# A change to a kernel

A Trainium2 kernel in raw Bass. Each change is traced through the code before it is run; then its result is given, and at the end why.

## The inputs

From the reference program:

~~~python
D_MODEL = 1024
BATCH = 1
SEQ = 128
DEPTH = 1
DEC_BATCH = 1
DEC_SEQ = 256
PAST_LEN = 128
GRID_W = 64
D_CONV = 512
CONV_W = 3
N_GLA_HEADS = 4
HEAD_DK = 128
HEAD_DV = 128
D_GLA_K = N_GLA_HEADS * HEAD_DK
D_GLA_V = N_GLA_HEADS * HEAD_DV
GLA_RANK = 16
GLA_GATE_NORM = 16.0
GLA_CHUNK = 64
N_EXPERTS = 64
TOP_K = 8
D_EXPERT = 256
D_SHARED = 256
ROUTED_SCALE = 2.5
EPS = 1e-6
SPLIT_SIZES = (D_CONV, D_CONV, D_CONV, D_GLA_K, D_GLA_K, D_GLA_V, D_GLA_V, GLA_RANK, GLA_RANK, D_MODEL, D_MODEL)
D_IN_PROJ = sum(SPLIT_SIZES)
kernel_name = "hybrid_diffusion_conv_gla_moe_step"
_drawn_inputs = setup_inputs
def setup_inputs(seed: int = 0) -> dict:
    key = jax.random.key(seed)
    ks = jax.random.split(key, 32)
    nrm = lambda i, shape, s: jax.random.normal(ks[i], shape, jnp.float32) * s
    L = DEPTH
    return {
        "x_prompt": nrm(0, (BATCH, SEQ, D_MODEL), 1.0),
        "x_sample": nrm(1, (DEC_BATCH, DEC_SEQ, D_MODEL), 1.0),
        "state_gla": nrm(2, (DEC_BATCH, DEPTH, 2, N_GLA_HEADS, HEAD_DK, HEAD_DV), 0.5),
        "c": nrm(3, (DEC_BATCH, D_MODEL), 1.0),
        "c_ctx": nrm(4, (D_MODEL,), 1.0),
        "w_mod": nrm(5, (L, D_MODEL, 6 * D_MODEL), 0.5 * D_MODEL ** -0.5),
        "b_mod": nrm(6, (L, 6 * D_MODEL), 0.02),
        "norm1_w": 1.0 + nrm(7, (L, D_MODEL), 0.02),
        "w_in": nrm(8, (L, D_MODEL, D_IN_PROJ), D_MODEL ** -0.5),
        "conv_w": nrm(9, (L, CONV_W, D_CONV), CONV_W ** -0.5),
        "conv_b": nrm(10, (L, D_CONV), 0.02),
        "w_decay": nrm(11, (L, 2, GLA_RANK, D_GLA_K), GLA_RANK ** -0.5),
        "b_decay": nrm(12, (L, 2, D_GLA_K), 0.1),
        "gla_norm_w": 1.0 + nrm(13, (L, N_GLA_HEADS, HEAD_DV), 0.02),
        "w_br_conv": nrm(14, (L, D_CONV, D_MODEL), D_CONV ** -0.5),
        "w_br_gla": nrm(15, (L, D_GLA_V, D_MODEL), D_GLA_V ** -0.5),
        "w_out": nrm(16, (L, D_MODEL, D_MODEL), D_MODEL ** -0.5),
        "norm2_w": 1.0 + nrm(17, (L, D_MODEL), 0.02),
        "w_router": nrm(18, (L, D_MODEL, N_EXPERTS), D_MODEL ** -0.5),
        "b_router": nrm(19, (L, N_EXPERTS), 0.01),
        "w_gate_e": nrm(20, (L, N_EXPERTS, D_MODEL, D_EXPERT), D_MODEL ** -0.5),
        "w_up_e": nrm(21, (L, N_EXPERTS, D_MODEL, D_EXPERT), D_MODEL ** -0.5),
        "w_down_e": nrm(22, (L, N_EXPERTS, D_EXPERT, D_MODEL), D_EXPERT ** -0.5),
        "w_gate_s": nrm(23, (L, D_MODEL, D_SHARED), D_MODEL ** -0.5),
        "w_up_s": nrm(24, (L, D_MODEL, D_SHARED), D_MODEL ** -0.5),
        "w_down_s": nrm(25, (L, D_SHARED, D_MODEL), D_SHARED ** -0.5),
        "final_norm_w": 1.0 + nrm(26, (D_MODEL,), 0.02),
    }
def setup_inputs(seed=0):
    import zlib
    import numpy as np
    out = dict(_drawn_inputs(seed))
    spreads = {}
    factors = {'state_gla': 7.984,
     'conv_b': 21.588,
     'gla_norm_w': 17.115,
     'final_norm_w': 21.423,
     'norm2_w': 4.194}
    for name, (base, spread) in spreads.items():
        noise = np.random.default_rng([zlib.crc32(name.encode()), seed]).standard_normal(out[name].shape)
        drawn = base * np.exp(spread * noise) if base else spread * noise
        out[name] = __import__('jax').numpy.asarray(drawn.astype(out[name].dtype))
    for name, factor in factors.items():
        out[name] = (out[name] * factor).astype(out[name].dtype)
    return out
~~~

## The kernel

This version passes the check below. Parts that the changes do not touch are left out, as marked.

~~~python
from contextlib import ExitStack
import concourse.bass as bass
from concourse import mybir
F32 = mybir.dt.float32
BF16 = mybir.dt.bfloat16
I32 = mybir.dt.int32
U8 = mybir.dt.uint8
ALU = mybir.AluOpType
ACT = mybir.ActivationFunctionType
AX = mybir.AxisListType
P = 128
D = 1024
KT = D // P
# ... lines 14 to 16 left out
NT = TOK // P
# ... lines 18 to 23 left out
CHUNK = 64
# ... lines 25 to 27 left out
NE = 64
# ... lines 29 to 34 left out
C_GBC = C_LR + 2 * RANK
C_GBG = C_GBC + D
UNITS = 5
# ... lines 38 to 51 stand in the diff
SCAN = {0: [0, 1, 2, 3, 4, 5], 1: [1, 0, 5, 4, 3, 2]}
LAST = {0: CHUNK - 1, 1: 0}
MID = {0: CHUNK // 2 - 1, 1: CHUNK // 2}
# ... lines 55 to 71 left out
def plan_jobs():
# ... lines 73 to 96 left out
    jobs += [("sgu", 0)] + [("hT", NT - 1, i) for i in range(2)] + [("r", NT - 1)]
    jobs += [("cnt",), ("pos",)]
    jobs += [("order",), ("sgu", 1), ("sgu", 2), ("ranks",)]
# ... lines 100 to 102 left out
def program(nc, x_prompt, x_sample, state_gla, c, c_ctx, w_mod, b_mod, norm1_w, w_in, conv_w, conv_b,
# ... lines 104 to 111 left out
    early, late = jobs.index(("go", CT - 1)) + 1, jobs.index(("sgu", 0))
# ... lines 113 to 118 left out
    rows_dram = nc.dram_tensor("expert_rows", [TOK * TOPK, D], F32).ap()
    with ExitStack() as ctx:
        def sem(name):
            return ctx.enter_context(nc.semaphore(name))
        SIZE = 53200
        arena = ctx.enter_context(nc.sbuf_tensor("arena", [P, SIZE], F32))
        banks = [ctx.enter_context(nc.psum_tensor(f"bank{i}", [P, 512], F32)) for i in range(8)]
        top = [0]
        def take(n):
            a = top[0]
            top[0] += n
            assert top[0] <= SIZE, (top[0], SIZE)
            return a
        def at(a, *shape):
            n = 1
            for s in shape:
                n *= s
            v = arena[:, a:a + n]
            if len(shape) == 2:
                return v.rearrange("p (a b) -> p a b", b=shape[1])
            if len(shape) == 3:
                return v.rearrange("p (a b c) -> p a b c", b=shape[1], c=shape[2])
            if len(shape) == 4:
                return v.rearrange("p (a b c d) -> p a b c d", b=shape[1], c=shape[2], d=shape[3])
            return v
        a_ring = take(UNITS * UNIT)
        ring = at(a_ring, UNITS, UNIT)
# ... lines 146 to 173 left out
        take(4 * 3 * UNIT - top[0])
        expert_w = at(0, NXS, 3 * UNIT)
# ... lines 176 to 191 left out
        assert top[0] == NXS * 3 * UNIT
# ... lines 193 to 207 left out
        scores, biased, rest, chosen, rank = (score_tile(n) for n in range(5))
        top8 = at(a_x + 3 * NE * 5, NT, 8)
        weight_sum = at(a_x + 3 * NE * 5 + 24, NT)
        key_row = at(a_x + 3584, NE)
        key_col = at(a_x + 3648, 1)
# ... lines 213 to 227 left out
        mask = [arena[:, a:a + TOK // 4].bitcast(U8) for a in (take(TOK // 4), take(TOK // 4))]
# ... lines 229 to 247 left out
        assert a_z + 1792 <= top[0]
        iota_i = at(take(P), P).bitcast(I32)
        iota1 = iota_i.bitcast(F32)
        part_i = at(take(1), 1).bitcast(I32)
        part_f = at(take(1), 1)
        far = at(take(2), 2)
        most_f = at(take(1), 1)
        most_i = at(take(1), 1).bitcast(I32)
        tok_far = at(take(2 * NT), 2, NT)
        a_before = take(64)
        before = arena[:, a_before:top[0]].bitcast(BF16)
        ones_b = arena[:, take(64):top[0]].bitcast(BF16)
        downward = at(a_before, P)
        chosen_b = arena[:, take(96):top[0]].bitcast(BF16).rearrange("p (t e) -> p t e", t=NT)
        ident = at(take(P), P)
        ones = at(take(P), P)
        stat = at(take(16), 16)
        stat2 = at(take(16), 16)
        sem_names = ("cond_in cond_zeroed lr_spread shared_in chosen_ready perm_ready order_ready vals_ready tokens_ready moe_done norm_w_in rows_in routed_ready final_sq final_sqrt final_ready mean_ready low_summed ssil_ready state_done out_done zeroed scale_ready norm2_in small_in x_in state_in wd_in lr_in mod_b_in router_in x_again_in "
# ... lines 267 to 271 left out
        S = {n: sem(n) for n in sem_names}
# ... lines 273 to 275 left out
        def bank(job):
            return banks[bank_of[job]]
        def full(eng, job):
            eng.wait_ge(bank_full[bank_of[job]], turn_of[job] + 1)
        def last_in(b):
            return [j for j in jobs if bank_of[j] == b][-1]
        def drained(eng, job):
            eng.wait_ge(bank_free[bank_of[job]], turn_of[job] + 1)
# ... lines 284 to 316 left out
        rows_all = arena[:, 0:NT * TOPK * D].rearrange("p (t k d) -> p t k d", t=NT, k=TOPK)
        low_rows_in = [sem(f"low_rows_in{t}") for t in range(NT)]
        high_rows_in = [sem(f"high_rows_in{t}") for t in range(NT)]
        ex_names = ("picked onehot_done tab_done rows_ready rows_seen xtr_done xT_a xT_b gu_done sil_done act_done "
                    "actp_done actT_done y_done y_a y_b").split()
        X = []
        for n in range(2):
            d = {k: sem(f"{k}_{n}") for k in ex_names}
            for k, m in (("w_gu", NXS), ("w_dn", NXS), ("gathered", 2), ("scattered", 2)):
                d[k] = [sem(f"{k}{i}_{n}") for i in range(m)]
            X.append(d)
        spill_ready = sem("spill_ready")
        experts = [(i, rank) for i, quad in enumerate(QUADS) for rank, off, width in quad]
        slot_of = {rank: j % NXS for j, (i, rank) in enumerate(experts)}
        turn_at = {rank: j // NXS + 1 for j, (i, rank) in enumerate(experts)}
        def tiles(quad):
            if len(quad) == 1:
# ... lines 334 to 343 stand in the diff
            eng.wait_ge(S["tokens_ready"], 1)
            most = eng.value_load(most_i[0:1, 0:1], min_val=0, max_val=TOK)
            for c in range(TOK // ROWS):
                with eng.If(most > ROWS * c):
                    body(eng, X[1], c)
        def pick(pool, b, s, e):
            return pool.tensor_copy(qv[:, b, s], vals[:, :, bass.ds(e, 1), :].rearrange("p t e v -> p t (e v)"))
        def mark(dve, b, s, off, width, falling=False):
            numbers = downward[:, P - width:P] if falling else iota1[:, 0:width]
            return dve.tensor_tensor(onehot[:, b, :, off:off + width],
                                     numbers.unsqueeze(1).to_broadcast([P, NT, width]),
                                     qv[:, b, s, :, 0:1].to_broadcast([P, NT, width]), ALU.is_equal)
        def table(pe, b, s, off, width):
            for t in range(NT):
                ins = pe.matmul(banks[7][off:off + width, 0:4], onehot[:, b, t, off:off + width], qv[:, b, s, t, :],
                                start=(t == 0), stop=(t == NT - 1))
            return ins
        def row_numbers(dve, b):
            dve.tensor_tensor(rows_i[:, b, :], banks[7][:, 1:3], far, ALU.add)
# ... lines 363 to 369 left out
        def scatter_rows(pool, x, g, b):
            pool.sem_inc(x["rows_seen"], 1)
            pool.indirect_dma_start(out=rows_dram,
                                    out_offset=bass.IndirectOffsetOnAxis(ap=rows_i[:, g, 1:2], axis=0),
                                    in_=y_e[b], in_offset=None,
                                    bounds_check=bound["scatter"], oob_is_err=False).then_inc(x["scattered"][b], 16)
# ... lines 376 to 383 left out
        def gate_up(pe, bank, parts):
            for k in range(KT):
                for off, width, u in parts:
                    w = expert_w[:, u, 0:2 * UNIT].rearrange("p (m k f) -> p m k f", m=2, f=DE)
                    ins = pe.matmul(bank[off:off + width, :], x_T[:, k, off:off + width], w[:, :, k, :],
# ... lines 389 to 403 left out
        def down(pe, parts):
            for k in range(2):
                for i in range(2):
                    for off, width, u in parts:
                        w = expert_w[:, u, 2 * UNIT:3 * UNIT].rearrange("p (k n) -> p k n", k=2)
                        ins = pe.matmul(banks[5 + i][off:off + width, :], actT_e[:, P * k + off:P * k + off + width],
# ... lines 410 to 412 left out
            return dve.tensor_scalar(y_e[b][:, 0:512], banks[5][:, :], wt[:, g:g + 1], None, ALU.mult)
        def weighted_b(act, b, g):
            return act.activation(y_e[b][:, 512:1024], banks[6][:, :], ACT.Copy, scale=wt[:, g:g + 1])
# ... lines 416 to 427 stand in the diff
            bound["scatter"] = pool.to_reg(TOK * TOPK - 1)
            pool.wait_ge(S["order_ready"], 1)
            pool.wait_ge(S["vals_ready"], 1)
            def prepare(i):
                if i >= 2:
                    pool.wait_ge(x["tab_done"], i - 1)
                for s, (rank, off, width) in enumerate(QUADS[i]):
                    e = pool.value_load(order_i[0:1, rank:rank + 1], min_val=0, max_val=NE - 1)
# ... lines 436 to 453 left out
            for i in range(NQ):
                if i:
                    scatter(i - 1)
                if i + 2 < NQ:
                    prepare(i + 2)
                    gather(i + 2)
            scatter(NQ - 1)
            for b in range(2):
                pool.wait_ge(x["scattered"][b], 16 * (NQ // 2))
            spill(pool, pool_spill)
            pool.sem_inc(S["moe_done"], 1)
        def pe_experts(pe, x):
            def look_up(i):
                if i == 0:
                    drained(pe, last_in(7))
# ... lines 469 to 471 left out
                for s, (rank, off, width) in enumerate(QUADS[i]):
                    ins = table(pe, i % 2, s, off, width)
# ... lines 474 to 484 left out
        def pe_loop(pe, x, look_up, transpose_x):
            for i, quad in enumerate(QUADS):
                parts = [(off, width, slot_of[rank]) for off, width, rank in tiles(quad)]
                for rank, off, width in quad:
                    pe.wait_ge(x["w_gu"][slot_of[rank]], 32 * turn_at[rank])
# ... lines 490 to 493 left out
                gate_up(pe, banks[2 + i % 2], parts).then_inc(x["gu_done"], 1)
                if i + 2 < NQ:
# ... lines 496 to 500 left out
                if i + 1 < NQ:
                    transpose_x(i + 1)
                for rank, off, width in quad:
                    pe.wait_ge(x["w_dn"][slot_of[rank]], 16 * turn_at[rank])
# ... lines 505 to 509 left out
        def act_x_half(act, x, i):
            act.wait_ge(x["xtr_done"], i + 1)
            if i:
                act.wait_ge(x["gu_done"], i)
            features_b(act).then_inc(x["xT_b"], 1)
        def act_experts(act, x):
            for i in range(NQ):
                act.wait_ge(x["gu_done"], i + 1)
# ... lines 518 to 524 left out
                if i + 1 < NQ:
# ... lines 526 to 528 left out
                if i >= 2:
                    act.wait_ge(x["scattered"][i % 2], 16 * (i // 2))
                weighted_b(act, i % 2, i % 4).then_inc(x["y_b"], 1)
        def dve_experts(dve, x):
            def one_hot(i):
                dve.wait_ge(x["picked"], i + 1)
                if i >= 2:
                    dve.wait_ge(x["tab_done"], i - 1)
                for s, (rank, off, width) in enumerate(QUADS[i]):
                    ins = mark(dve, i % 2, s, off, width, rank % 2 == 1)
                ins.then_inc(x["onehot_done"], 1)
            def numbers(i):
                dve.wait_ge(x["tab_done"], i + 1)
                if i >= 4:
                    dve.wait_ge(x["scattered"][i % 2], 16 * (i // 2 - 1))
                row_numbers(dve, i % 4).then_inc(x["rows_ready"], 1)
            def x_half(i):
                dve.wait_ge(x["xtr_done"], i + 1)
                if i:
                    dve.wait_ge(x["gu_done"], i)
                features_a(dve).then_inc(x["xT_a"], 1)
            return one_hot, numbers, x_half
        def dve_loop(dve, x, link, one_hot, numbers, x_half):
            for i in range(NQ):
                if i + 2 < NQ:
# ... lines 554 to 556 left out
                if i + 2 < NQ:
                    numbers(i + 2)
                if i + 1 < NQ:
                    x_half(i + 1)
                dve.wait_ge(x["y_done"], i + 1)
                if i >= 2:
                    dve.wait_ge(x["scattered"][i % 2], 16 * (i // 2))
                weighted_a(dve, i % 2, i % 4).then_inc(x["y_a"], 1)
                if i in (4, 5, 6):
                    link(dve.tensor_tensor(y_shared[:, i - 4, :], y_shared[:, i - 4, :], g2_rows[:, SEQ_OF[i - 4], :], ALU.mult))
                    link(dve.tensor_tensor(x1[:, i - 4, :], x1[:, i - 4, :], y_shared[:, i - 4, :], ALU.add))
        def sp_spill(sp, x, c):
            if c == 0:
                sp.wait_ge(spill_ready, 1)
# ... lines 571 to 577 stand in the diff
            with pool.Fori(0, NE) as e:
                n = e + NE * c
                pool.wait_ge(x["onehot_done"], e + (1 + (NE + 1) * c))
# ... lines 581 to 586 left out
                pool.wait_ge(x["scattered"][0], 16 * n + 16)
        def pe_spill(pe, x, c):
# ... lines 589 to 592 left out
            with pe.Fori(0, NE) as e:
# ... lines 594 to 601 left out
                gate_up(pe, banks[2], whole).then_inc(x["gu_done"], 1)
# ... lines 603 to 607 left out
        def act_spill(act, x, c):
            with act.Fori(0, NE) as e:
# ... lines 610 to 612 left out
                act.wait_ge(x["gu_done"], n + 1)
# ... lines 614 to 618 left out
        def dve_spill(dve, x, c):
            if c == 0:
                dve.wait_ge(spill_ready, 1)
                ins = dve.tensor_tensor(vals[:, :, :, 0], vals[:, :, :, 0],
                                        room.unsqueeze(1).to_broadcast([P, NT, NE]), ALU.subtract)
            else:
                dve.wait_ge(x["y_a"], NE * c)
                ins = dve.tensor_scalar(vals[:, :, :, 0], vals[:, :, :, 0], -float(ROWS), None, ALU.add)
            ins.then_inc(x["onehot_done"], 1)
            with dve.Fori(0, NE) as e:
                n = e + NE * c
                dve.wait_ge(x["picked"], n + 1)
                mark(dve, 0, 0, 0, ROWS).then_inc(x["onehot_done"], 1)
# ... lines 632 to 639 left out
        def vector_part_a(dve, link):
# ... lines 641 to 648 left out
            link(dve.tensor_scalar(stat[:, 3:6], stat[:, 0:3], 1.0 / D, EPS, ALU.mult, ALU.add))
# ... lines 650 to 656 left out
            link(dve.tensor_copy(part_f, part_i))
            link(dve.tensor_copy(iota1, iota_i))
            link(dve.memset(far[:, 0:1], FAR))
            link(dve.memset(far[:, 1:2], TOPK * FAR))
            for t in range(NT):
                dve.tensor_scalar(tok_far[:, 0, t:t + 1], part_f, float(P * t) - FAR, None, ALU.add)
                link(dve.tensor_scalar(tok_far[:, 1, t:t + 1], part_f, float(P * t) - FAR, float(TOPK), ALU.add, ALU.mult))
            link(dve.tensor_reduce(eye32, ident.rearrange("p (q r) -> p r q", r=32), AX.X, ALU.add))
# ... lines 665 to 667 left out
            def mod_bias(g):
                job = ("mod", g)
                full(dve, job)
                if g == 0:
                    ins = dve.tensor_tensor(mod_rows[:, 0, :], bank(job)[:, :], mod_rows[:, 0, :], ALU.add)
                else:
                    for q in range(4):
                        r = slice(32 * q, 32 * q + 2)
                        ins = dve.tensor_tensor(mod_rows[r, g, :], bank(job)[r, :], mod_rows[r, g, :], ALU.add)
# ... lines 677 to 681 left out
            full(dve, job)
# ... lines 683 to 688 left out
            full(dve, job)
# ... lines 690 to 692 left out
            link(dve.scalar_tensor_tensor(out=scale1, in0=modT[:, 2:4].rearrange("p q b s -> p (q b) s"), scalar=1.0,
                                          in1=cols[:, 0:8].unsqueeze(2).to_broadcast([P, KT, 2]),
                                          op0=ALU.add, op1=ALU.mult))
            dve.sem_inc(S["scale_ready"], 1)
            for k in range(0, KT, 2):
                job = ("xT", k)
                full(dve, job)
                for s, (a, b) in enumerate(((0, CTX), (CTX, TOK))):
                    ins = dve.tensor_scalar(hT[:, k, a:b], bank(job)[:, a:b], scale1[:, k, s:s + 1],
                                            modT[:, k // 4, k % 4, s:s + 1], ALU.mult, ALU.add)
                free(ins, job)
            job = ("lr",)
            full(dve, job)
            free(dve.tensor_copy(lrT, bank(job)[:, 0:TOK]), job)
            for d in range(2):
                for h in range(NH):
                    job = ("z", d, h)
                    full(dve, job)
                    free(dve.tensor_scalar(zz[:, d, h, :], bank(job)[:, 0:TOK], cols[:, 36 + 4 * d + h:37 + 4 * d + h],
                                           None, ALU.add), job)
# ... lines 713 to 716 left out
            link(dve.scalar_tensor_tensor(out=zf, in0=zf, scalar=0.0, in1=cf, op0=ALU.min, op1=ALU.subtract))
            for d in range(2):
                for h in range(NH):
                    ins = dve.tensor_tensor_scan(cum[:, d, h, :], restart, zz[:, d, h, :], 0.0, ALU.mult, ALU.add)
# ... lines 721 to 727 left out
            for d in range(2):
                b = chunks(cum, d)
                last = b[:, :, LAST[d]:LAST[d] + 1].to_broadcast([P, 24, CHUNK])
# ... lines 731 to 733 left out
                dve.tensor_tensor(chunks(key_f, d), mid, b, ALU.subtract)
                link(dve.tensor_tensor(chunks(qry_f, d), b, mid, ALU.subtract))
# ... lines 736 to 740 left out
            for n in range(CT):
                job = ("gc", n)
                full(dve, job)
# ... lines 744 to 751 left out
            for n in range(CT):
                line = gated_u[:, n, :]
                w = conv_rows - 2
                link(dve.tensor_scalar(conv_acc[:, 0:w], line[:, 1:w + 1], cols[:, 20 + n:21 + n], cols[:, 28 + n:29 + n],
                                       ALU.mult, ALU.add))
                for tap, off in ((0, 0), (2, 2)):
                    link(dve.scalar_tensor_tensor(out=conv_acc[:, 0:w], in0=line[:, off:off + w],
                                                  scalar=cols[:, 16 + 4 * tap + n:17 + 4 * tap + n],
                                                  in1=conv_acc[:, 0:w], op0=ALU.mult, op1=ALU.add))
# ... lines 761 to 775 left out
            def norms(h):
                job = ("ss", h)
                full(dve, job)
                ins = dve.tensor_scalar(rms_o[:, h, :], bank(job)[:, 0:TOK], 1.0 / P, EPS, ALU.mult, ALU.add)
                free(ins, job)
                drained(dve, job)
            for h in range(NH):
                for d in range(2):
                    job = ("sc", d, h)
                    full(dve, job)
                    if h >= 2:
                        full(dve, ("o", h - 2))
                    free(dve.copy_predicated(masked[:, h % 2, d, :], mask[d], bank(job)[:, 0:TOK]), job)
                for d in range(2):
# ... lines 790 to 792 left out
                    for i in range(2):
                        full(dve, ("up", d, h, i))
                    link(dve.tensor_copy(states[:, w, 0, :], up[0]))
                    def step(out, old, n):
                        return dve.scalar_tensor_tensor(out=out, in0=old, scalar=decay[n], in1=up[n],
                                                        op0=ALU.mult, op1=ALU.add)
# ... lines 799 to 805 left out
                full(dve, job)
# ... lines 807 to 822 left out
            for q in range(2):
                r = slice(32 * q, 32 * q + 2)
                link(dve.scalar_tensor_tensor(out=mod_rows[r, 2, :], in0=mod_rows[r, 2, :], scalar=1.0,
                                              in1=norm2_rows[r, :], op0=ALU.add, op1=ALU.mult))
            dve.sem_inc(S["mod_ready"], 1)
            for n in range(KT):
                job = ("mc", n)
                full(dve, job)
# ... lines 831 to 834 left out
                full(dve, job)
# ... lines 836 to 839 left out
                link(dve.tensor_tensor(merged[:, n, :], merged[:, n, :], g_gla[:, n, :], ALU.add))
            dve.sem_inc(S["merged_ready"], 1)
            dve.wait_ge(S["x_again_in"], 32)
            def residual(t):
                for i in range(2):
                    job = ("out", i, t)
                    full(dve, job)
# ... lines 847 to 854 left out
                    dve.tensor_tensor(x1[:, t, part], x1[:, t, part], tmp[:, n % 2, :], ALU.add).then_inc(S["x1_ready"], 1)
            def second_norm(t):
                dve.wait_ge(S["x1_sq"], 2 * t + 1)
                link(dve.tensor_scalar(stat[:, 11 + t:12 + t], stat[:, 8 + t:9 + t], 1.0 / D, EPS, ALU.mult, ALU.add))
# ... lines 859 to 866 left out
                link(dve.tensor_tensor(h2[:, t, :].rearrange("s (k p) -> s p k", k=KT),
                                       x1n.rearrange("s (p k) -> s p k", k=KT),
                                       shift2_rows[:, SEQ_OF[t], :].rearrange("s (p k) -> s p k", k=KT), ALU.add))
                dve.sem_inc(S["h2_ready"], 1)
            def features(t):
                job = ("hT", t, 0)
                full(dve, job)
                free(dve.tensor_copy(hT[:, 0:4, P * t:P * t + P], bank(job).rearrange("p (k s) -> p k s", s=P)), job)
            def choose(t):
                drained(dve, ("r", t))
                link(dve.tensor_tensor(biased[:, t, :], scores[:, t, :], router_b, ALU.add))
                link(dve.max(top8[:, t, :], biased[:, t, :]))
# ... lines 879 to 884 stand in the diff
            residual(1)
            features(0)
            second_norm(1)
# ... lines 888 to 894 left out
        def vector_part_b(dve, link):
            link(dve.tensor_tensor(scores, scores, chosen, ALU.mult))
            link(dve.tensor_reduce(weight_sum, scores, AX.X, ALU.add))
# ... lines 898 to 907 stand in the diff
            dve.sem_inc(S["perm_ready"], 1)
            link(dve.tensor_scalar(below[0:NE, :], key_row[0:NE, :], key_col[0:NE, 0:1], None, ALU.is_lt))
            dve.sem_inc(S["perm_ready"], 1)
            free(dve.tensor_copy(count_row, bank(("cnt",))[:, 0:NE]), ("cnt",))
            job = ("pos",)
            full(dve, job)
            free(dve.scalar_tensor_tensor(out=vals[:, :, :, 0],
                                          in0=bank(job)[:, 0:NT * NE].rearrange("p (t e) -> p t e", t=NT), scalar=1.0,
                                          in1=chosen, op0=ALU.add, op1=ALU.mult), job)
            job = ("order",)
            full(dve, job)
            ins = dve.tensor_copy(order_i[0:1, :], bank(job)[0:1, 0:NE])
            free(ins, job)
            drained(dve, job)
            dve.sem_inc(S["order_ready"], 1)
            link(dve.tensor_scalar(downward, iota1, -1.0, float(P + 1), ALU.mult, ALU.add))
            for t in range(NT):
                ins = dve.tensor_tensor_scan(rank[:, t, :], ones[:, 0:NE], chosen[:, t, :], 0.0, ALU.mult, ALU.add)
            link(ins)
            link(dve.tensor_tensor(rank, rank, chosen, ALU.subtract))
            for t in range(NT):
                dve.tensor_scalar(vals[:, t, :, 1], ones[:, 0:NE], tok_far[:, 0, t:t + 1], None, ALU.mult)
                dve.tensor_scalar(vals[:, t, :, 2], rank[:, t, :], tok_far[:, 1, t:t + 1], None, ALU.add)
            link(dve.scalar_tensor_tensor(out=vals[:, :, :, 3], in0=scores, scalar=ROUTED_SCALE,
                                          in1=weight_sum.unsqueeze(2).to_broadcast([P, NT, NE]),
                                          op0=ALU.mult, op1=ALU.mult))
            dve.sem_inc(S["vals_ready"], 1)
            one_hot, numbers, x_half = dve_experts(dve, X[0])
            def shared_product(t):
                job = ("sgu", t)
                full(dve, job)
# ... lines 939 to 946 left out
            numbers(0)
            numbers(1)
# ... lines 949 to 951 left out
            full(dve, job)
            link(dve.tensor_scalar(room, bank(job)[:, 0:NE], float(NARROW), 32.0, ALU.is_lt, ALU.mult))
            link(dve.tensor_tensor(count_row, count_row, room, ALU.subtract))
            for edge in (MIDDLE, BIG):
                ins = dve.tensor_scalar(above, bank(job)[:, 0:NE], float(edge), 32.0, ALU.is_lt, ALU.mult)
                if edge == BIG:
# ... lines 958 to 961 left out
                link(dve.tensor_tensor(room, room, above, ALU.add))
                link(dve.tensor_tensor(count_row, count_row, above, ALU.subtract))
            link(dve.tensor_scalar(room, room, 32.0, None, ALU.add))
            link(dve.tensor_reduce(most_f, count_row, AX.X, ALU.max))
            link(dve.tensor_scalar(most_f, most_f, -32.0, 0.0, ALU.add, ALU.max))
            link(dve.tensor_copy(most_i, most_f))
            dve.sem_inc(S["tokens_ready"], 1)
            for t in range(NT):
                job = ("shT", t)
                full(dve, job)
# ... lines 972 to 975 left out
            dve_loop(dve, X[0], link, one_hot, numbers, x_half)
            spill(dve, dve_spill)
            def joined(t):
                dve.wait_ge(high_rows_in[t], 16)
                r = rows_all[:, t]
                link(dve.tensor_tensor(r[:, 4:6, :], r[:, 4:6, :], r[:, 6:8, :], ALU.add))
                link(dve.tensor_tensor(r[:, 4, :], r[:, 4, :], r[:, 5, :], ALU.add))
                dve.wait_ge(S["low_summed"], t + 1)
                for i in range(2):
                    part = slice(512 * i, 512 * i + 512)
                    ins = dve.tensor_tensor(r[:, 4, part], r[:, 4, part], banks[2 * t + i][:, :], ALU.add)
                link(ins)
                link(dve.tensor_tensor(r[:, 4, :], r[:, 4, :], g2_rows[:, SEQ_OF[t], :], ALU.mult))
                link(dve.tensor_tensor(x1[:, t, :], x1[:, t, :], r[:, 4, :], ALU.add))
                dve.sem_inc(S["routed_ready"], 1)
            def normed(t):
                dve.wait_ge(S["final_sq"], t + 1)
                link(dve.tensor_scalar(stat[:, t:t + 1], stat2[:, t:t + 1], 1.0 / D, EPS, ALU.mult, ALU.add))
# ... lines 994 to 1004 left out
        def _(sp):
            sp.dma_start(scond[:, 0, :], c_ctx.rearrange("(p k) -> p k", k=KT)).then_inc(S["cond_in"], 16)
            sp.dma_start(scond[:, 1, :], c.rearrange("b (p k) -> (b p) k", k=KT)).then_inc(S["cond_in"], 16)
            for n, u in enumerate(units):
                if n >= UNITS:
                    old = units[n - UNITS]
                    if old[0] == "mod" and old[2] < KT - 1:
                        sp.wait_ge(S["mod_unit_used"], (KT - 1) * old[1] + old[2] + 1)
                    else:
                        full(sp, last_job(old))
                sp.dma_start(unit_view(u), unit_source(u)).then_inc(unit_in[n % UNITS], 16)
            sp.wait_ge(S["merged_ready"], 1)
            for n, w in enumerate((w_gate_s, w_up_s)):
                sp.dma_start(shared_w[:, n, :], w[0].rearrange("(p k) f -> p (k f)", p=P)).then_inc(S["shared_in"], 16)
# ... lines 1019 to 1028 stand in the diff
            full_rows = rows_dram.rearrange("(t p k) d -> t p k d", p=P, k=TOPK)
            for t in range(NT):
                sp.dma_start(rows_all[:, t, 0:4, :], full_rows[t][:, 0:4, :]).then_inc(low_rows_in[t], 16)
                sp.dma_start(rows_all[:, t, 4:8, :], full_rows[t][:, 4:8, :]).then_inc(high_rows_in[t], 16)
            for t in range(NT):
                sp.wait_ge(S["final_ready"], t + 1)
                dst = y_prompt[0] if t == 0 else y_sample[0, P * (t - 1):P * t, :]
                sp.dma_start(dst, x1[:, t, :]).then_inc(S["out_done"], 16)
            sp.wait_ge(S["out_done"], 16 * 4)
        @block.gpsimd
        def _(pool):
            count = [0]
            def link(ins):
                count[0] += 1
                ins.then_inc(S["pool_chain"], 1)
                pool.wait_ge(S["pool_chain"], count[0])
# ... lines 1045 to 1064 left out
            link(pool.memset(before, 1.0))
            link(pool.affine_select(out=before, in_=before, compare_op=ALU.is_gt, fill=0.0, base=0,
# ... lines 1067 to 1074 left out
        def _(act):
            count = [0]
            def link(ins):
                count[0] += 1
                ins.then_inc(S["act_chain"], 1)
                act.wait_ge(S["act_chain"], count[0])
# ... lines 1081 to 1114 left out
            act.dma_start(router_b, b_router.to_broadcast([P, NE])).then_inc(S["router_in"], 16)
            act.dma_start(wr, w_router[0].rearrange("(p k) n -> p k n", p=P)).then_inc(S["router_in"], 16)
            act.wait_ge(S["scale_ready"], 1)
            for k in range(1, KT, 2):
                job = ("xT", k)
                full(act, job)
# ... lines 1121 to 1124 left out
            for n in range(CT):
                full(act, ("u", n))
# ... lines 1127 to 1134 left out
            for n in range(CT):
                full(act, ("gb", n))
# ... lines 1137 to 1143 left out
            for name, dst, scale in (("k", kT, 1.0), ("q", qT, float(P) ** -0.5)):
                for n in range(CT):
                    full(act, (name, n))
                    free(act.activation(dst[:, n, :], bank((name, n))[:, 0:TOK], ACT.Copy, scale=scale), (name, n))
            for t in range(NT):
                full(act, ("v", t))
                free(act.activation(v_sb[:, t, :], bank(("v", t))[:, :], ACT.Copy), ("v", t))
            for n in range(CT):
                full(act, ("go", n))
                free(act.activation(y_gla[:, n, :], bank(("go", n))[:, 0:TOK], ACT.Silu), ("go", n))
            for d in range(2):
                for h in range(NH):
                    full(act, ("kt", d, h))
                    free(act.activation(k_tail[:, d, h, :], bank(("kt", d, h))[:, 0:TOK], ACT.Copy), ("kt", d, h))
            for h in range(NH):
                full(act, ("o", h))
# ... lines 1160 to 1212 left out
            for t in range(NT):
                full(act, ("sgu", t))
                act.activation(act_h[:, t, :], bank(("sgu", t))[:, 0:DE], ACT.Silu).then_inc(S["ssil_ready"], 1)
# ... lines 1216 to 1223 left out
            act.dma_start(last_w, final_norm_w.unsqueeze(0).to_broadcast([P, D])).then_inc(S["norm_w_in"], 16)
# ... lines 1225 to 1233 left out
        def _(pe):
# ... lines 1235 to 1238 left out
            def start(job):
                if turn_of[job]:
                    pe.wait_ge(bank_free[bank_of[job]], turn_of[job])
                return bank(job)
            def finish(ins, job):
                ins.then_inc(bank_full[bank_of[job]], 1)
# ... lines 1245 to 1287 left out
            finish(ins, job)
# ... lines 1289 to 1291 left out
            finish(pe.transpose(ps[:, 0:44], rows_in[0:44, :], ident[0:44, 0:44]), job)
# ... lines 1293 to 1300 left out
            finish(ins, job)
            drained(pe, ("lr",))
            pe.wait_ge(S["wd_in"], 32 * NH)
            for d in range(2):
                for h in range(NH):
# ... lines 1306 to 1308 left out
                    finish(pe.matmul(ps[:, 0:TOK], wd[r, d, P * h:P * h + P], lrT[r, :], start=True, stop=True), job)
            for name in ("u", "gc", "gb", "k", "q"):
                project(name, CT)
            for t in range(NT):
# ... lines 1313 to 1320 left out
                finish(ins, job)
# ... lines 1322 to 1325 left out
            for d in range(2):
                for h in range(NH):
# ... lines 1328 to 1332 left out
                    finish(ins, job)
# ... lines 1334 to 1336 left out
            def sums(h):
# ... lines 1338 to 1340 left out
                finish(pe.matmul(ps[:, 0:TOK], ones, squares[:, h % 2, :], start=True, stop=True), job)
            for h in range(NH):
                for d in range(2):
# ... lines 1344 to 1348 left out
                    finish(ins, job)
                for d in range(2):
# ... lines 1351 to 1358 left out
                    for i in range(2):
                        finish(done[i], ("up", d, h, i))
# ... lines 1361 to 1379 left out
                finish(ins, job)
# ... lines 1381 to 1385 left out
            for name, s, i, r, part in ROW_JOBS:
                ps = start((name, s, i))
                finish(pe.matmul(ps[:, :], sel[r:r + 2, s, :], mod_rows[r:r + 2, part, :], start=True, stop=True),
# ... lines 1389 to 1391 left out
            for n in range(KT):
                for name, y in (("c", y_conv), ("g", y_gla)):
# ... lines 1394 to 1400 left out
                    finish(ins, job)
            pe.wait_ge(S["merged_ready"], 1)
            def project_out(t):
                for i in range(2):
# ... lines 1405 to 1413 left out
                    finish(ins, job)
            def to_features(t):
                pe.wait_ge(S["h2_ready"], t + 1)
                for i in range(2):
# ... lines 1418 to 1421 left out
                    finish(ins, job)
            def route(t):
                for i in range(2):
                    drained(pe, ("hT", t, i))
                pe.wait_ge(S["router_in"], 32)
                job = ("r", t)
                ps = start(job)
# ... lines 1429 to 1450 stand in the diff
            for t in range(NT):
                pe.matmul(ps[:, 0:NE], ones_b, chosen_b[:, t, :], start=(t == 0), stop=(t == NT - 1))
            for t in range(NT):
                ins = pe.matmul(ps[0:NE, NE:NE + 1], chosen_b[:, t, :], ones_b[:, 0:1], start=(t == 0), stop=(t == NT - 1))
            finish(ins, job)
            job = ("pos",)
            ps = start(job)
            for t in range(NT):
                for u in range(t):
# ... lines 1460 to 1470 stand in the diff
            shared_gate_up(2)
            job = ("ranks",)
            ps = start(job)
            pe.wait_ge(S["perm_ready"], 2)
            finish(pe.matmul(ps[:, 0:NE], ones[0:NE, :], below[0:NE, :], start=True, stop=True), job)
            for t in range(NT):
# ... lines 1477 to 1481 left out
                finish(ins, job)
            transpose_x(0)
            for t in range(NT):
                drained(pe, ("shT", t))
                for i in range(2):
# ... lines 1487 to 1491 left out
                    finish(ins, job)
            for job in jobs[-5:]:
                drained(pe, job)
            pe_loop(pe, X[0], look_up, transpose_x)
# ... lines 1496 to 1506 left out
            def link(ins):
                count[0] += 1
                ins.then_inc(S["dve_chain"], 1)
                dve.wait_ge(S["dve_chain"], count[0])
# ... lines 1511 to 1533 left out
~~~

## The check

Each version is built for the chip and then run in the instruction-level simulator with its race detector on. The run must end, and the outputs must be finite and agree with the reference within bounds. A version can fail by a data race, a semaphore race, a deadlock, NaN or inf, wrong values, a read of memory that it has not written, or a refusal by the build. The simulator fills memory that was never written with NaN and refuses most reads of bytes that still belong to an earlier tile.

## Change 1, to the kernel above

~~~diff
--- before.py
+++ after.py
@@ -38,14 +38,17 @@
 UNIT = 2048
 NXS = 6
 FAR = 8192.0
-BIG, MIDDLE = 8, 24
+FIXED = 2
+PRIOR = 65536.0
+BIG, MIDDLE = FIXED + 8, FIXED + 24
 def plan_quads():
-    big = [[(r, 0, 128)] for r in range(BIG)]
+    fixed = [[(r, 0, 128)] for r in range(FIXED)]
+    big = [[(r, 0, 128)] for r in range(FIXED, BIG)]
     pairs = [[(BIG + i, 0, 96), (NE - 1 - i, 96, 32)] for i in range(MIDDLE - BIG)]
     half = (NE - MIDDLE - len(pairs)) // 2
     pairs += [[(MIDDLE + i, 0, 64), (NE - 1 - len(pairs) - i, 64, 64)] for i in range(half)]
-    n = len(big) + len(pairs)
-    return [big.pop(0) if -(-i * BIG // n) < -(-(i + 1) * BIG // n) else pairs.pop(0) for i in range(n)]
+    n, m = len(big) + len(pairs), len(big)
+    return fixed + [big.pop(0) if -(-i * m // n) < -(-(i + 1) * m // n) else pairs.pop(0) for i in range(n)]
 QUADS = plan_quads()
 NQ = len(QUADS)
 NARROW = NE - (MIDDLE - BIG)
@@ -334,10 +337,11 @@
                 return [(0, 128, quad[0][0])]
             step = 64 if quad[0][2] == 64 else 32
             return [(off + d, step, rank) for rank, off, width in quad for d in range(0, width, step)]
-        def load_expert(eng, x, e, u):
+        def load_gate_up(eng, x, e, u):
             for n, w in enumerate((w_gate_e, w_up_e)):
                 eng.dma_start(expert_w[:, u, UNIT * n:UNIT * n + UNIT],
                               w[0, bass.ds(e, 1)].rearrange("a (p k) f -> p (a k f)", p=P)).then_inc(x["w_gu"][u], 16)
+        def load_down(eng, x, e, u):
             eng.dma_start(expert_w[:, u, 2 * UNIT:3 * UNIT],
                           w_down_e[0, bass.ds(e, 1)].rearrange("a (p k) n -> p (a k n)", p=P)).then_inc(x["w_dn"][u], 16)
         def spill(eng, body):
@@ -416,12 +420,19 @@
         def sp_experts(sp, x):
             sp.wait_ge(S["order_ready"], 1)
             for j, (i, rank) in enumerate(experts):
+                if rank < FIXED:
+                    continue
                 e = sp.value_load(order_i[0:1, rank:rank + 1], min_val=0, max_val=NE - 1)
                 if j == 4:
+                    full(sp, ("sgu", NT - 1))
+                if j == 5:
                     full(sp, ("sy", NT - 1, 1))
                 if j >= NXS:
+                    sp.wait_ge(x["gu_done"], experts[j - NXS][0] + 1)
+                load_gate_up(sp, x, e, j % NXS)
+                if j >= NXS:
                     sp.wait_ge(x["y_done"], experts[j - NXS][0] + 1)
-                load_expert(sp, x, e, j % NXS)
+                load_down(sp, x, e, j % NXS)
         def pool_experts(pool, link):
             x = X[0]
             bound["gather"] = pool.to_reg(TOK - 1)
@@ -571,7 +582,8 @@
             with sp.Fori(0, NE) as e:
                 n = e + NE * c
                 sp.wait_ge(x["y_done"], n + 1)
-                load_expert(sp, x, e, 0)
+                load_gate_up(sp, x, e, 0)
+                load_down(sp, x, e, 0)
         def pool_spill(pool, x, c):
             if c == 0:
                 pool.sem_inc(spill_ready, 1)
@@ -879,6 +891,10 @@
                 link(dve.match_replace(rest[:, t, :], top8[:, t, :], biased[:, t, :], -3e38))
                 link(dve.tensor_tensor(chosen[:, t, :], rest[:, t, :], biased[:, t, :], ALU.not_equal))
                 link(dve.tensor_copy(chosen_b[:, t, :], chosen[:, t, :]))
+            link(dve.tensor_copy(key_row[0:NE, :], iota1[0:NE, 0:NE]))
+            link(dve.tensor_scalar(key_row[0:NE, 0:FIXED], key_row[0:NE, 0:FIXED], -PRIOR, None, ALU.add))
+            link(dve.tensor_scalar(key_col[0:NE, :], part_f[0:NE, :], 1.0, None, ALU.add))
+            link(dve.tensor_scalar(key_col[0:FIXED, :], key_col[0:FIXED, :], -PRIOR, None, ALU.add))
             dve.wait_ge(S["router_in"], 32)
             residual(0)
             second_norm(0)
@@ -898,10 +914,9 @@
             link(dve.reciprocal(weight_sum, weight_sum))
             full(dve, ("cnt",))
             link(dve.scalar_tensor_tensor(out=key_row[0:NE, :], in0=bank(("cnt",))[0:NE, 0:NE], scalar=float(NE),
-                                          in1=iota1[0:NE, 0:NE], op0=ALU.mult, op1=ALU.subtract))
+                                          in1=key_row[0:NE, :], op0=ALU.mult, op1=ALU.subtract))
             link(dve.scalar_tensor_tensor(out=key_col[0:NE, :], in0=bank(("cnt",))[0:NE, NE:NE + 1], scalar=float(NE),
-                                          in1=part_f[0:NE, :], op0=ALU.mult, op1=ALU.subtract))
-            link(dve.tensor_scalar(key_col[0:NE, :], key_col[0:NE, :], -1.0, None, ALU.add))
+                                          in1=key_col[0:NE, :], op0=ALU.mult, op1=ALU.subtract))
             link(dve.tensor_scalar(above[0:NE, :], key_row[0:NE, :], key_col[0:NE, 0:1], None, ALU.is_gt))
             link(dve.tensor_reduce(rank_col[0:NE, :], above[0:NE, :], AX.X, ALU.add))
             link(dve.tensor_scalar(perm[0:NE, :], iota1[0:NE, 0:NE], -1.0, rank_col[0:NE, 0:1], ALU.add, ALU.is_equal))
@@ -1019,10 +1034,17 @@
             sp.dma_start(shared_w[:, 2, :].rearrange("p (k n) -> p k n", k=2),
                          w_down_s[0].rearrange("(k p) n -> p k n", p=P)).then_inc(S["shared_in"], 16)
             sp.wait_ge(S["out_done"], 16)
-            for t in range(NT):
+            def store_h2(t):
                 sp.wait_ge(S["h2_ready"], t + 1)
                 sp.dma_start(h2_dram[P * t:P * t + P, :], h2[:, t, :]).then_inc(S["h2_out"], 16)
+            store_h2(0)
+            store_h2(1)
             full(sp, ("out", 1, NT - 1))
+            load_gate_up(sp, X[0], 0, 0)
+            load_down(sp, X[0], 0, 0)
+            store_h2(2)
+            load_gate_up(sp, X[0], 1, 1)
+            load_down(sp, X[0], 1, 1)
             sp_experts(sp, X[0])
             spill(sp, sp_spill)
             sp.wait_ge(S["moe_done"], 1)
@@ -1429,22 +1451,24 @@
                 for k in range(KT):
                     ins = pe.matmul(ps[:, 0:NE], hT[:, k, P * t:P * t + P], wr[:, k, :], start=(k == 0), stop=(k == KT - 1))
                 finish(ins, job)
-            def shared_gate_up(t):
+            def shared_gate_up(t, first=0, last=KT):
                 job = ("sgu", t)
-                ps = start(job)
-                for k in range(KT):
+                ps = bank(job) if first else start(job)
+                for k in range(first, last):
                     ins = pe.matmul(ps[:, :], hT[:, k, P * t:P * t + P],
                                     shared_w[:, 0:2, DE * k:DE * k + DE], start=(k == 0), stop=(k == KT - 1))
-                finish(ins, job)
+                if last == KT:
+                    finish(ins, job)
             for t in range(NT):
                 project_out(t)
                 if t:
                     to_features(t - 1)
                     route(t - 1)
             pe.wait_ge(S["shared_in"], 48)
-            shared_gate_up(0)
+            shared_gate_up(0, 0, 3)
             to_features(NT - 1)
             route(NT - 1)
+            shared_gate_up(0, 3, 5)
             pe.wait_ge(S["chosen_ready"], 1)
             job = ("cnt",)
             ps = start(job)
@@ -1460,11 +1484,13 @@
                     pe.matmul(ps[:, NE * t:NE * t + NE], ones_b, chosen_b[:, u, :], start=(u == 0), stop=False)
                 ins = pe.matmul(ps[:, NE * t:NE * t + NE], before, chosen_b[:, t, :], start=(t == 0), stop=True)
             finish(ins, job)
+            shared_gate_up(0, 5, 7)
             job = ("order",)
             ps = start(job)
             pe.wait_ge(S["perm_ready"], 1)
             finish(pe.matmul(ps[0:1, 0:NE], part_f[0:NE, :], perm[0:NE, :], start=True, stop=True), job)
             look_up, transpose_x = pe_experts(pe, X[0])
+            shared_gate_up(0, 7, KT)
             shared_gate_up(1)
             look_up(0)
             look_up(1)
~~~

### Trace

1. The hunks, in order.
 - Constants and `plan_quads`: adds `FIXED = 2` and `PRIOR`, sets `BIG, MIDDLE` to 10 and 26, and changes `QUADS`, `NQ` and `NARROW`.
 - `load_expert` is split into `load_gate_up` (`w_gu`) and `load_down` (`w_dn`).
 - `sp_experts`: skips ranks below 2, moves the waits at j == 4 and j == 5, and lets the gate/up refill wait on `gu_done`.
 - `sp_spill`: calls the two halves, same three DMAs.
 - `vector_part_a`: prefills `key_row` and `key_col`, with `-PRIOR` in the first two entries.
 - `vector_part_b`: subtracts those prefills and drops the separate -1.
 - sync block: `store_h2`, and experts 0 and 1 loaded into slots 0 and 1 before `order_i` exists.
 - PE: `("sgu", 0)` is cut into k ranges 0-3, 3-5, 5-7 and 7-8 between other jobs.

2. Quads by hand, before the change. BIG = 8 and MIDDLE = 24 give 8 big quads, 16 pairs of 96/32, and half = (64 - 24 - 16) // 2 = 12 pairs of 64/64. NQ = 8 + 16 + 12 = 36.
 After: 2 fixed quads and 8 big (ranks 2..9). The 16 pairs are (10+i, 63-i), covering 10..25 and 63..48. Then half = (64 - 26 - 16) // 2 = 11 pairs (26+i, 47-i), covering 26..36 and 47..37. Every rank 0..63 appears once. n = 35, m = 8, NQ = 2 + 35 = 37.
 The interleave pops a big at i = 0 (0 < 1). At i = 34 both ceilings are 8, so the last quad is the pair (36, 37). Coverage closes, but NQ has gone from even to odd.

3. Which lines use NQ by parity? At the end of `pool_experts`: `for b in range(2): pool.wait_ge(x["scattered"][b], 16 * (NQ // 2))`. Buffers go by i % 2, as `weighted_a(dve, i % 2, i % 4)` and the waits on `x["scattered"][i % 2]` show, and `scatter_rows` increments `x["scattered"][b]` by 16.
 With NQ = 36 each buffer has 18 scatters, total 288, and the wait asks 288. With NQ = 37 buffer 0 has i = 0, 2, ..., 36, which is 19 scatters and total 304. The wait asks 16 * 18 = 288. Buffer 1 has 18 and its wait is full.

4. Is the value 288 on `scattered[0]` already there when scatter 36 is issued? For i = 36 both writers of `y_e[0]` first wait `x["scattered"][0], 16 * (36 // 2)` = 288, which is scatter 34 landed. Scatter 36 reads what they wrote. So the final wait on buffer 0 passes as soon as it is reached and says nothing about scatter 36.
 Because scatter 36 follows that threshold, no increment of it can stand in for an earlier one, so this is not an ambiguous semaphore.

5. Does something later order scatter 36 before its readers? Pool goes on with `spill(pool, pool_spill)` and then `pool.sem_inc(S["moe_done"], 1)`. The spill body sits under `eng.If(most > ROWS * c)` and uses `X[1]`, whose `scattered` semaphores are different ones.
 The sync engine does `sp.wait_ge(S["moe_done"], 1)` and then `sp.dma_start(rows_all[:, t, 0:4, :], full_rows[t][:, 0:4, :])`, with `full_rows` a view of `rows_dram`. Scatter 36 writes `rows_dram` at the rows of experts ranked 36 and 37.
 The Trainium skill's DMA page says that nothing orders DMAs across the engines and that a DMA reading what another wrote must wait on the first one's completion semaphore. That wait is missing here: `moe_done` follows only the issue of scatter 36. The write and the loads touch the same DRAM bytes unordered.

6. Other NQ uses. `scatter(i - 1)` for i up to 36 and `scatter(NQ - 1)` issue all 37. `numbers(i)` waits `16 * (i // 2 - 1)`, at i = 36 that is 272, scatter 32 landed, whose row slot 32 % 4 = 0 is the one reused. `banks[2 + i % 2]` does not care about parity of the total. These close.

7. Does the order agree with the fixed loads? `key_row` entry n becomes 64*count - (n + 1), plus 65536 for n = 0, 1; `key_col` matches, since `part_f + 1` equals `iota1`. Values stay below 2^24, exact in fp32.
 The rank is the number of larger keys. The same PRIOR is added to both fixed experts: key 0 is 65536 + 64*c0 - 1, key 1 is 65536 + 64*c1 - 2. With c0 = 40 and c1 = 50 expert 1 gets rank 0. Then `order_i[0]` = 1, and `prepare` picks expert 1's tokens by `order_i[0:1, rank:rank + 1]`, while `load_gate_up(sp, X[0], 0, 0)` put expert 0's weights in slot 0.
 The tokens of both would then pass through the other's weights. It happens only where c1 > c0, which depends on the drawn inputs.

8. Slot refill. For j = 6, slot 0, the gate/up load waits `gu_done` >= 1, when PE has finished reading that part; the down load waits `y_done` >= 1. The parts do not overlap: 0..2*UNIT and 2*UNIT..3*UNIT. PE waits `32 * turn_at` and `16 * turn_at`, and the early loads give 32 and 16 on slots 0 and 1. `down(i)` needs no weights later than its own quad's, so no cycle shows.

9. Early loads. Slot 0 covers arena floats 0..6144, slot 1 covers 6144..12288, after `full(sp, ("out", 1, NT - 1))` and, for slot 1, h2_ready 3. The tenants of float 10240 and beyond, and the placement of shared weights under slots 4 and 5, are in left-out lines, so no finding rests on them. The same holds for earlier users of `a_x + 3584`.

10. Split `("sgu", 0)`. Only k = 0 starts and only k = 7 stops, and `finish` comes once. Between the pieces come `hT`, `r`, `cnt`, `pos` and `order`. If one of them shared its bank, `start` would wait on a turn not yet finished. The bank plan is left out. A round of eight banks would hold sgu 0, hT, hT, r, cnt, pos and order apart, so nothing printed shows a cycle.

11. Weighing. The unwaited scatter 36 is independent of schedule: where no spill runs, no chain orders it with the sync engine's loads of `rows_dram`. The swapped fixed experts are possible and would show only as wrong values when the outputs are compared, after the race is met. The forecast is a data race on `rows_dram` between the last scatter and the reload.

Verdict before the run: it fails with a data race (chance of passing: 4 in 100).

### Result

The version failed with a data race.

~~~text
RaceCondition: Single-core race (core 0)
READ(expert_rows) without proper synchronization with prior op WRITE(expert_rows) that updates scattered0_0 to 304, but this READ only waited on scattered0_0 >= 288. Both are SDMA packets (numbered per (queue, engine) ring, over the whole run, in the order their producers registered them): prior is packet #73 on SWDGE queue 0 (qPoolDynamic) engine 0; current is packets on HWDGE queue of SP (qSPDynamicHW) engines 0,1,2,3,4,5,6,7,8,9,10,11,12,13,14,15 (#254 on engine 0): different DMA queues, and nothing but a waited semaphore orders packets across queues. Remedy: wait the earlier DMA's semaphor [cut]
Prior Instruction I-2918 :  PL DMACopy out=[dt.float32@expert_rows_set:[[1024, 3072], [1, 1024]]] in=[dt.float32@arena_set+45056:[[53200, 128], [1, 1024]], dt.int32@arena_set+52341:[[53200, 128], [1, 1]], R[Pool_val_3071_1429]] queue=qPoolDynamic mode=Copy oob_is_err=False cce_op=AluOpType.bypass single_packet=False ant_dge_precooked=False  update:S[scattered0_0]+=16
Current Instruction I-1361 :  SP DMACopy wait:S[moe_done]>=1 out=[dt.float32@arena_set:[[53200, 128], [1, 4096]]] in=[dt.float32@expert_rows_set:[[8192, 128], [1, 4096]]] queue=qSPDynamicHW mode=Copy oob_is_err=True cce_op=AluOpType.bypass single_packet=False ant_dge_precooked=True  update:S[low_rows_in0]+=16
~~~

## Trying a fix

Steps 3 to 5 found this: I-2918 is quad 36's scatter, raising scattered0_0 from 288 to 304, while I-1361 trusts moe_done behind a wait for 288. The end wait must count per buffer, 19 and 18. Step 7's equal PRIOR is mended too, lest fixed experts swap.

~~~diff
--- before.py
+++ after.py
@@ -471,5 +471,5 @@
             scatter(NQ - 1)
             for b in range(2):
-                pool.wait_ge(x["scattered"][b], 16 * (NQ // 2))
+                pool.wait_ge(x["scattered"][b], 16 * ((NQ + 1 - b) // 2))
             spill(pool, pool_spill)
             pool.sem_inc(S["moe_done"], 1)
@@ -893,7 +893,9 @@
                 link(dve.tensor_copy(chosen_b[:, t, :], chosen[:, t, :]))
             link(dve.tensor_copy(key_row[0:NE, :], iota1[0:NE, 0:NE]))
-            link(dve.tensor_scalar(key_row[0:NE, 0:FIXED], key_row[0:NE, 0:FIXED], -PRIOR, None, ALU.add))
+            for n in range(1, FIXED + 1):
+                link(dve.tensor_scalar(key_row[0:NE, 0:n], key_row[0:NE, 0:n], -PRIOR, None, ALU.add))
             link(dve.tensor_scalar(key_col[0:NE, :], part_f[0:NE, :], 1.0, None, ALU.add))
-            link(dve.tensor_scalar(key_col[0:FIXED, :], key_col[0:FIXED, :], -PRIOR, None, ALU.add))
+            for n in range(1, FIXED + 1):
+                link(dve.tensor_scalar(key_col[0:n, :], key_col[0:n, :], -PRIOR, None, ALU.add))
             dve.wait_ge(S["router_in"], 32)
             residual(0)
~~~

The waits become 304 and 288, exactly what 19 and 18 scatters give, so neither can deadlock and moe_done follows every scatter. Expert 0 now carries 131072 and expert 1 65536. Counts add at most 64 * 384 = 24576, so ranks 0 and 1 are certain and the keys stay exact below 2^24. What remains is a fault met only after the reload, or one in left-out lines. A pass is likely. Chance of passing: 88 in 100.

The patched version passed the check.

The pass confirms that waits for 304 and 288 are reachable and that the race on `expert_rows` is gone in the simulator; the patched version was not run on a chip. The wait hunk cures the fault, waits for nothing beyond the issued scatters and gives up no part of the change. The `PRIOR` hunks were not tested alone: the pass does not prove that equal priors would have failed on these inputs.

## Why change 1 failed

The deciding rule, as the message puts it, is that nothing but a waited semaphore orders packets across queues; the Trainium skill's DMA page likewise tells the author to wait on the first DMA's completion semaphore. Before the change the same closing line was complete because `NQ` was even, 36, so both buffers had equally many scatters.

A chip could read stale expert rows; this was not run.

The trace in hindsight. The forecast was right. Steps 3 to 5 decided it, and the message confirms their counts. One detail of step 1 is false: `NARROW = NE - (MIDDLE - BIG)` does not change, since it is 64 - 16 = 48 both before and after; the forecast does not rest on it. The swapped fixed experts of step 7 follow from the printed keys where c1 > c0, but the first run stopped at the race and the patched version gives the two experts different priors, so no run shows that fault. Steps 9 and 10 rested on left-out lines, step 10 on a guessed bank round. The patched version leaves both parts as they were and passed, so neither hid a fault that the check finds; the guessed bank round itself stays unshown.

To carry over. When a change alters the number of items that alternate between two buffers, recount the final waits per buffer, since a wait for `N // 2` completions covers both only while N is even.
